# A change to a kernel

A Trainium2 kernel in raw Bass. Each change is traced through the code before it is run; then its result is given, and at the end why.

## The inputs

From the reference program:

~~~python
D_MODEL = 2048
BATCH = 1
SEQ = 256
DEPTH = 1
DEC_BATCH = 8
DEC_SEQ = 8
PAST_LEN = 2048
PAGE_SIZE = 128
CONV_W = D_MODEL // 4
NSA_W = D_MODEL // 2
MLSTM_W = D_MODEL // 4
MIX_W = CONV_W + NSA_W + MLSTM_W
CONV_K = 3
HEAD_DIM = 64
NSA_HEADS = NSA_W // HEAD_DIM
NSA_KV_HEADS = 4
NSA_GROUP = NSA_HEADS // NSA_KV_HEADS
CMP_STRIDE = 16
CMP_BLOCK = 2 * CMP_STRIDE
SEL_BLOCK = 64
SEL_TOPN = 16
WINDOW = 512
SEL_QBLOCK = 64
WIN_QBLOCK = 128
MLSTM_HEADS = 4
MLSTM_DH = MLSTM_W // MLSTM_HEADS
MLSTM_CHUNK = 64
PEER_HEADS = 8
PEER_NKEYS = 128
PEER_EXPERTS = PEER_NKEYS * PEER_NKEYS
PEER_DKEY = 256
PEER_TOPK = 16
PEER_TBLOCK = 128
RMS_EPS = 1e-6
MASK_BIG = 1e9
SPLIT_SIZES = (CONV_W, CONV_W, CONV_W, NSA_W, 6 * NSA_KV_HEADS * HEAD_DIM, 3 * NSA_HEADS,
               MLSTM_W, MLSTM_W, MLSTM_W, MLSTM_W, MLSTM_HEADS, MLSTM_HEADS)
IN_COLS = sum(SPLIT_SIZES)
kernel_name = 'hymba_conv_nsa_mlstm_peer_step'
~~~

The reference program's inputs, by name, type and shape:

~~~text
x_prompt: float32 [1, 256, 2048]
x_sample: float32 [8, 8, 2048]
cache_nsa_kv: float32 [1, 160, 128, 4, 4, 64]
state_win_kv: float32 [1, 8, 512, 2, 4, 64]
state_conv: float32 [1, 8, 2, 512]
state_mlstm_C: float32 [1, 8, 4, 128, 128]
state_mlstm_n: float32 [1, 8, 4, 128]
state_mlstm_m: float32 [1, 8, 4]
page_table: int32 [8, 16]
norm1_g: float32 [1, 2048]
w_in: float32 [1, 2048, 6200]
conv_w: float32 [1, 3, 512]
mlstm_gate_b: float32 [1, 2, 4]
mlstm_norm_g: float32 [1, 512]
w_out: float32 [1, 2048, 2048]
norm2_g: float32 [1, 2048]
peer_wq: float32 [1, 2048, 2048]
peer_subkeys: float32 [1, 8, 2, 128, 128]
peer_u: float32 [1, 16384, 2048]
peer_v: float32 [1, 16384, 2048]
final_norm_g: float32 [2048]
~~~

## The kernel

This version passes the check below. Parts that the changes do not touch are left out, as marked.

~~~python
from contextlib import ExitStack
import numpy as np
import concourse.bass as bass
from concourse import mybir
F32 = mybir.dt.float32
I32 = mybir.dt.int32
BF16 = mybir.dt.bfloat16
U32 = mybir.dt.uint32
ALU = mybir.AluOpType
ACT = mybir.ActivationFunctionType
AX = mybir.AxisListType.X
P = 128
D = 2048
SEQ, DEC_B, DEC_S = 256, 8, 8
# ... lines 15 to 20 left out
MH, DH = 4, 128
PH, NKEY, TOPK = 8, 128, 16
# ... lines 23 to 33 left out
ZC = 6200
TILES = 3
ROWS = [128, 128, 64]
KT = D // P
TOK = SEQ + DEC_B * DEC_S
WC = 512
NFULL = ZC // WC
# ... lines 41 to 47 stand in the diff
    parts = {}
    parts["ident"] = np.eye(P)
    parts["ones"] = np.ones((P, P))
# ... lines 51 to 87 left out
        if self.i is not None and sem in self.per:
            return self.i * self.per[sem] + (self.base.get(sem, 0) + self.n.get(sem, 0))
        return self.n.get(sem, 0)
    def sig(self, ins, sem, amount=1):
        assert self.i is None or sem in self.per, "a semaphore without a count for this loop"
# ... lines 93 to 107 left out
def bc(ap, shape):
    return ap.to_broadcast(shape)
def hybrid_step(nc, at, ncol, const, x_prompt, x_sample, cache_nsa_kv, state_win_kv, state_conv, state_mlstm_C,
                state_mlstm_n, state_mlstm_m, page_table, norm1_g, w_in, conv_w, mlstm_gate_b, mlstm_norm_g,
# ... lines 112 to 118 stand in the diff
        CONST = 0
        SMALL = CONST + ncol
        R_BUF = SMALL + 1500
        R_H = R_BUF + NBUF * D
        R_ACC = R_H + 2 * D
        R_PROD = R_ACC + D
        R_X = R_PROD + D // 2
        R_XT = R_X + D
        R_Y = R_XT + D
        R_SKT = R_Y + D
        R_RING = R_SKT + D
        R_Z = R_RING + NSLOT * KS * WC
        R_TEMP = R_Z + 2 * ZC
        ARENA = 53200
        arena = ctx.enter_context(nc.sbuf_tensor("arena", [P, ARENA], F32))
        def mem(start, cols):
            assert start + cols <= ARENA
            return arena[:, start:start + cols]
        def mem3(start, a, b):
            return mem(start, a * b).rearrange("p (a b) -> p a b", a=a)
        KONST = mem(CONST, ncol)
        X, XT, Y = mem(R_X, D), mem3(R_XT, KT, P), mem(R_Y, D)
        QP = mem3(R_Y, 16, P)
        RING = mem(R_RING, NSLOT * KS * WC).rearrange("p (s k n) -> p s k n", s=NSLOT, k=KS)
# ... lines 143 to 148 stand in the diff
        H = [mem(R_H, D), mem(R_H + D, D), mem(R_H, D)]
        ACC = mem(R_ACC, D)
        PROD = mem(R_PROD, D // 2).bitcast(BF16)
        PP = mem(R_RING, 2048).rearrange("p (u g n) -> p u g n", u=2, g=4)
        PPT = mem3(R_RING + 2048, 2, 512)
        PCM, PCT = mem(R_RING + 3072, 256), mem(R_RING + 3328, 256)
        VBD = mem3(R_RING + 3584, 2, 512)
        KC = mem3(R_RING + 4608, 2, 16)
# ... lines 157 to 190 left out
        XSQ = mem(R_TEMP + 3584, D)
# ... lines 192 to 203 left out
        G1T, G2T, GB = small(KT), small(KT), small(8)
        ss, rstd = small(4), small(4)
# ... lines 206 to 220 left out
        ps = ctx.enter_context(nc.psum_tensor("ps", [P, 8, 512], F32))
        ld_const, ld_x, ld_small, ld_pt = sem("ld_const"), sem("x_in"), sem("ld_small"), sem("ld_page_table")
        v_own, a_own, a_xn, v_set = sem("vector_step_done"), sem("x_ss"), sem("x_scaled"), sem("places_set")
        v_rstd1, t_x, v_xt = sem("rstd1_ready"), sem("x_transposed"), sem("xt_stored")
# ... lines 225 to 230 stand in the diff
        v_qb, t_cmp, a_cmp, t_kt, a_kt = sem("qb_ready"), sem("cmp_kv_done"), sem("cmp_kv_stored"), sem("keys_transposed"), sem("keys_stored")
        t_wins, t_small, t_sel = sem("win_scores_done"), sem("cmp_new_scores_done"), sem("sel_scores_done")
# ... lines 233 to 246 left out
        v_bm, t_ml, v_wl, a_wl, v_decd, t_decb, v_kw, t_c, v_c, st_c = (
# ... lines 248 to 253 left out
        ld_g2, ld_gf, ld_sk, t_sk, v_sk, t_qp, a_qp, t_sc, a_sc = (
            sem("norm2_g_in"), sem("final_g_in"), sem("subkeys_in"), sem("subkeys_transposed"), sem("subkeys_t_stored"), sem("peer_q_done"),
            sem("peer_q_stored"), sem("key_scores_done"), sem("key_scores_stored"))
        v_cd, a_cd, v_route, v_acc0 = sem("candidates_shifted"), sem("gates_exp"), sem("routes_ready"), sem("peer_sum_starts")
# ... lines 258 to 264 left out
        YM = CONV_W + NSA_W
        UNITS = [(br, kv) for br in (1, 2) for kv in range(KVH)]
# ... lines 267 to 272 stand in the diff
        AT_ROWS, AT_STATE, AT_OUT, AT_WQ = [None, 5, 4], [None, None, 5], [None, 6, 6], [None, 7, 7]
        def w_part(w, c, part):
            return w[0].rearrange("(k p) n -> p k n", p=P)[:, KS * part:KS * part + KS, bass.ts(c, WC)]
        def sample_nsa(pe):
            ident, comp = k_("ident"), k_("compress")
            pe.sem_inc(t_pv, 7)
            with pe.Fori(0, DEC_B) as b:
# ... lines 280 to 323 left out
                def turn(n):
                    bank = 4 + n % 2
# ... lines 326 to 366 left out
        def prompt_nsa(pe, t):
            ident, comp = k_("ident"), k_("compress")
# ... lines 369 to 402 left out
            for n, (br, kv) in enumerate(UNITS):
# ... lines 404 to 413 left out
                for g in range(GRP):
                    for kt in range(t + 1):
                        o = ZKV + 512 * br + 256 + kv * 64
                        last = nc.tensor.matmul(ps[:, 6 + n % 2, g * 64:g * 64 + 64], PPT[:, kt, g * P:g * P + P],
                                                Z[kt][:, o:o + 64], start=(kt == 0), stop=(kt == t))
                last.then_inc(t_uv, 1)
        @block.sync
        def _(sp):
            sp.dma_start(KONST, const).then_inc(ld_const, 16)
            sp.dma_start(GB, mlstm_gate_b.rearrange("a b h -> a (b h)").to_broadcast([P, 8])).then_inc(ld_small, 16)
            sp.dma_start(PT_ROW[0:1, :], page_table.rearrange("(a b) g -> a (b g)", a=1)).then_inc(ld_pt, 16)
            x_rows = [x_prompt[0, 0:P], x_prompt[0, P:SEQ], x_sample.rearrange("b s d -> (b s) d")]
# ... lines 426 to 452 stand in the diff
                    sp.dma_start(p_rows[0, 0, q].rearrange("p a h d -> p (a h d)"), kv[:, 0:1024]).then_inc(st_out, 16)
                    sp.dma_start(p_win[0, 0, q].rearrange("p a h d -> p (a h d)"), kv[:, 1024:1536]).then_inc(st_out, 16)
                else:
                    sp.dma_start(new_kv, kv).then_inc(st_kv, 16)
                    sp.dma_start(s_rows[0].rearrange("b s a h d -> (b s) (a h d)"), kv[:, 0:1024]).then_inc(st_out, 16)
# ... lines 458 to 460 left out
                    def pages(b, part, done):
                        for g in range(NPAGE):
                            page = sp.value_load(PT_ROW[0:1, bass.ds(b * NPAGE + g, 1)], min_val=0, max_val=159)
                            sp.dma_start(PAGES[g][:, part], cache_nsa_kv[0].rearrange("g p a h d -> g p (a h d)")[bass.ds(page, 1)]
                                         .rearrange("g p n -> (g p) n")[:, part]).then_inc(done, 16)
# ... lines 466 to 503 left out
                if t < 2:
                    sp.dma_start(ext[2 + P * t:2 + P * t + P], u).then_inc(st_u, 16)
                    sp.wait_ge(st_u, 32 + 16 * t)
                    if t == 1:
                        sp.dma_start(p_conv[0, 0], ext[256:258]).then_inc(st_out, 16)
                    for j, o in ((0, ZQ + 512), (1, CH)):
                        sp.dma_start(Z[t][:, o:o + 512], ext[P * t + j:P * t + j + P]).then_inc(ld_u, 16)
                else:
# ... lines 512 to 514 left out
                    sp.dma_start(s_conv[0], ext[:, 8:10]).then_inc(st_out, 16)
                    for j, o in ((0, ZQ + 512), (1, CH)):
                        sp.dma_start(Z[t][r, o:o + 512], ext[:, j:j + 8]).then_inc(ld_u, 16)
                if t < 2:
                    sp.wait_ge(v_uy, NU * t + NU)
                for n in range(4):
                    sp.dma_start(RING[:, n], w_part(w_out, 0, n)).then_inc(w_slot[n], 16)
                if t == 1:
                    for h in range(MH):
                        sp.wait_ge(v_c, h + 1)
                        sp.dma_start(p_C[0, 0, h], CP).then_inc(st_c, 16)
                    sp.wait_ge(v_no, 1)
                    sp.dma_start(p_n[0, 0], N32[32:36]).then_inc(st_out, 16)
                    sp.dma_start(p_m[0], MNEW[0:1, 1]).then_inc(st_out, 16)
                if t == 2:
                    sp.dma_start(N32[0:32], state_mlstm_n[0].rearrange("b h d -> (b h) d")).then_inc(ld_m, 16)
                    sp.dma_start(M0B[0:8], state_mlstm_m[0]).then_inc(ld_m, 16)
                    for n in range(2 * MH):
                        h = n % MH
                        if 1 <= n <= MH:
                            sp.wait_ge(t_num, 2 * MH + n)
# ... lines 536 to 538 left out
                        if n >= MH:
                            sp.wait_ge(v_c, n + 1)
                            sp.dma_start(s_C[0].rearrange("b h d e -> h d b e")[h], MC).then_inc(st_c, 16)
                    sp.wait_ge(v_no, 2)
                    sp.dma_start(s_n[0].rearrange("b h d -> (b h) d"), N32[0:32]).then_inc(st_out, 16)
                    for b in range(DEC_B):
                        sp.dma_start(s_m[0, b:b + 1], MNEW[8 * b:8 * b + 1, 2]).then_inc(st_out, 16)
# ... lines 546 to 554 stand in the diff
                                 state_win_kv[0].rearrange("b w a h d -> b w (a h d)")[:, 8:WIN]).then_inc(st_out, 16)
                    sp.dma_start(s_win[0].rearrange("b w a h d -> b w (a h d)")[:, WIN - 8:WIN],
                                 new_kv.rearrange("(b s) n -> b s n", s=8)[:, :, 1024:1536]).then_inc(st_out, 16)
                if t:
                    sp.wait_ge(v_x2, t)
                    sp.dma_start(x2_rows[t - 1], ACC).then_inc(st_x2, 16)
            sp.wait_ge(v_route, TILES)
            sp.dma_start(GFB, final_norm_g.rearrange("(a n) -> a n", a=1).to_broadcast([P, D])).then_inc(ld_gf, 16)
            sp.wait_ge(st_x2, 32)
            for t in range(2):
                sp.dma_start(X2[:, t], x2_rows[t]).then_inc(ld_x2, 16)
            for t in range(TILES):
                sp.wait_ge(v_out, t + 1)
                out = y_prompt[0, P * t:P * t + P] if t < 2 else y_sample.rearrange("b s d -> (b s) d")
                sp.dma_start(out, (X2[:, t] if t < 2 else ACC)[rows(t)]).then_inc(st_out, 16)
            sp.wait_ge(st_c, 16 * 2 * MH)
            sp.wait_ge(st_out, 16 * 23)
        @block.tensor
# ... lines 573 to 609 stand in the diff
                    if n % 4 == 3:
                        last.then_inc(t_qk, 1)
                def mlstm_qk():
                    for n, o in ((0, ZMQ), (1, ZMK)):
                        for h in range(MH):
                            last = nc.tensor.transpose(ps[:, 3 + 2 * n, h * P:h * P + r], z[0:r, o + h * P:o + h * P + P], ident[0:r, 0:r])
# ... lines 616 to 664 left out
                if t:
                    pe.wait_ge(v_bm, t)
                    pe.wait_ge(v_hn, MH * t + MH)
# ... lines 668 to 673 left out
                    for h in range(MH):
                        n_c = MH * (t - 1) + h
                        pe.wait_ge(v_kw, n_c + 1)
                        if h:
                            pe.wait_ge(v_c, n_c)
# ... lines 679 to 688 left out
                    pe.wait_ge(v_c, MH * t)
                    nc.tensor.transpose(ps[0:36, 0, 0:128], NO, ident).then_inc(t_no, 1)
                    pe.wait_ge(v_no, t)
                pe.wait_ge(v_y, t + 1)
                pe.wait_ge(v_hn, MH * t + MH)
                transposed(t, Y, t_y)
                for c in range(4):
# ... lines 696 to 702 stand in the diff
                        last.then_inc(w_used, 1)
                if t == 0:
                    pe.wait_ge(ld_sk, 16)
                    for j in range(4):
                        for q in range(4):
                            last = nc.tensor.transpose(ps[:, j, q * P:q * P + P], SK[:, 4 * j + q], ident)
# ... lines 709 to 713 left out
                for c in range(4):
                    if c >= 2:
                        pe.wait_ge(a_qp, 16 * t + 4 * c - 4)
# ... lines 717 to 723 stand in the diff
                                                        start=(s == 0 and k == 0), stop=(s == 3 and k == KS - 1))
                        last.then_inc(w_used, 1)
# ... lines 726 to 728 left out
                        last = nc.tensor.matmul(ps[0:r, j, q * P:q * P + P], QP[:, 4 * j + q, 0:r], SKT[:, 4 * j + q], start=True, stop=True)
                    last.then_inc(t_sc, 1)
# ... lines 731 to 758 stand in the diff
                    for bank, out in ((3, MQT[:, :, 0:m]), (5, MKT[:, :, P * (t % 2):P * (t % 2) + m])):
                        act.wait_ge(t_mt, 2 * t + 1 + bank // 5)
                        nc.scalar.copy(out, ps[:, bank].rearrange("p (h n) -> p h n", h=MH)[:, :, 0:m]).then_inc(a_mt, 1)
                if t < 2:
                    mlstm_qk()
                    act.wait_ge(v_pcm, t + 1)
                    nc.scalar.activation(PCM, PCM, ACT.Exp, scale=SCALE).then_inc(a_pce, 1)
                    def unit_exp(n):
                        act.wait_ge(v_um, NU * t + n + 1)
                        for g in range(GRP):
                            row = PP[:, n % 2, g, 0:(t + 1) * P]
                            nc.scalar.activation(row, row, ACT.Exp, bias=pmx[:, n % 2, g:g + 1], scale=SCALE,
                                                 accum_out=psm[:, n % 2, g:g + 1]).then_inc(a_ue, 1)
                    unit_exp(0)
                    for n in range(NU):
                        act.wait_ge(t_uv, NU * t + n) if NU * t + n else None
                        for kt in range(t + 1):
                            act.wait_ge(t_ut, UT0[t] + (t + 1) * n + kt + 1)
                            nc.scalar.copy(PPT[:, kt], ps[:, 4 + kt, :]).then_inc(a_ut, 1)
# ... lines 778 to 781 left out
                else:
                    with act.Fori(0, DEC_B // 2) as bb:
                        for x in range(2):
# ... lines 785 to 789 left out
                            nc.scalar.copy(CK.rearrange("p a b -> p (a b)"), ps[:, 6, 0:256]).then_inc(a_cmp, 1)
                            nc.scalar.copy(CV, ps[:, 6, 256:512]).then_inc(a_cmp, 1)
                            def keys(g):
# ... lines 793 to 797 left out
                                bank = (4, 2)[g % 2]
# ... lines 799 to 811 left out
                            nc.scalar.activation(PC[:, 0:127], PC[:, 0:127], ACT.Exp, bias=smx[:, 0:1], scale=SCALE,
                                                 accum_out=ssum[:, 0:1]).then_inc(a_p, 1)
# ... lines 814 to 827 left out
                nc.scalar.activation(MT2[r, t], MT2[r, t], ACT.Exp, scale=-1.0).then_inc(a_mf, 1)
# ... lines 829 to 831 left out
                for h in range(MH):
                    act.wait_ge(v_md, MH * t + h + 1)
                    nc.scalar.activation(MW[r, 0:w], MD[r, 0:w], ACT.Exp, bias=MT1[r, t, h:h + 1]).then_inc(a_mw, 1)
                    nc.scalar.activation(EX[r, 0:1 + t // 2], EX[r, 0:1 + t // 2], ACT.Exp).then_inc(a_mw, 1)
                    act.wait_ge(t_mwt, MH * t + h + 1)
                    nc.scalar.copy(MWT[r, 0:w], ps[r, 2, 0:w]).then_inc(a_mwt, 1)
# ... lines 838 to 849 left out
                nc.scalar.activation(SSQ[r, t], SSQ[r, t], ACT.Sqrt).then_inc(a_ssq, 1)
                for j in range(4):
                    act.wait_ge(t_y, 4 * t + j + 1)
                    nc.scalar.copy(XT[:, 4 * j:4 * j + 4, 0:m], ps[:, j].rearrange("p (q n) -> p q n", q=4)[:, :, 0:m]).then_inc(a_yt, 1)
# ... lines 854 to 856 left out
                nc.scalar.activation(Y[r], X[r], ACT.Square, accum_out=ss[r, 1:2]).then_inc(a_ss2, 1)
                act.wait_ge(v_ss2, 2 * t + 1)
                nc.scalar.activation(rstd[r, 1:2], ss[r, 1:2], ACT.Sqrt).then_inc(a_ss2, 1)
                act.wait_ge(v_ss2, 2 * t + 2)
                nc.scalar.activation(H[t][r], X[r], ACT.Copy, scale=rstd[r, 1:2]).then_inc(a_h, 1)
                for k in range(KT):
                    if k % 4 == 0:
# ... lines 864 to 870 stand in the diff
                        gelu_exp(PH * (t - 1) + AT_WQ[t])
                for j in range(4):
                    act.wait_ge(t_sc, 4 * t + j + 1)
                    nc.scalar.copy(SC[r, 4 * j:4 * j + 4], ps[r, j].rearrange("p (q n) -> p q n", q=4)).then_inc(a_sc, 1)
                act.wait_ge(v_cd, t + 1)
                nc.scalar.activation(GG[r, t % 2], GG[r, t % 2], ACT.Exp).then_inc(a_cd, 1)
            def final_norm(t):
                x2 = X2[:, t] if t < 2 else ACC
                nc.scalar.activation(JUNK[t % 2][rows(t)], x2[rows(t)], ACT.Square, accum_out=ss[rows(t), t:t + 1]).then_inc(a_ss3, 1)
                act.wait_ge(v_ss3, t + 1)
                nc.scalar.activation(rstd[rows(t), t:t + 1], ss[rows(t), t:t + 1], ACT.Sqrt).then_inc(a_ss3, 1)
# ... lines 882 to 890 left out
        def _(dve):
# ... lines 892 to 897 left out
            def expert_steps(i, t, first, last):
                r = slice(0, P)
                for n in range(first, last):
                    dve.wait_ge(g_in[n % NBUF], i * 128 + (16 * (n // NBUF) + 16))
                    if n < 16:
                        nc.vector.tensor_tensor_reduce(out=PROD[r], in0=BUF[r, n % NBUF], in1=H[t][r], scale=1.0, scalar=0.0, op0=ALU.mult,
                                                       op1=ALU.add, accum_out=DOTS[r, n:n + 1]).then_inc(g_used, 1)
# ... lines 905 to 918 left out
            def first_mean(t):
                dve.wait_ge(a_own, 2 * t + 1)
                nc.vector.tensor_scalar(ss[rows(t), 0:1], ss[rows(t), 0:1], 1.0 / D, EPS, ALU.mult, ALU.add).then_inc(v_rstd1, 1)
            def first_rstd(t):
                dve.wait_ge(a_own, 2 * t + 2)
                nc.vector.reciprocal(rstd[rows(t), 0:1], rstd[rows(t), 0:1]).then_inc(v_rstd1, 1)
# ... lines 925 to 957 left out
            def best(r, vals, idx, src, work, n):
                for first in (True, False):
# ... lines 960 to 963 left out
                    for i in range(n):
                        ins = nc.vector.max_index(idx[r, i, k], vals[r, i, k], (src if first else work)[r, i])
                        if first:
                            ins = nc.vector.match_replace(work[r, i], vals[r, i, k], src[r, i], NEG)
                    own(ins)
            dve.wait_ge(ld_const, 16)
            own(nc.vector.memset(GE1, 0.0))
            own(nc.vector.memset(NO, 0.0))
# ... lines 972 to 986 stand in the diff
                for bank in range(2):
                    dve.wait_ge(t_qk, 3 * t + bank + 1)
                    for e in range(2):
                        for x in range(2):
                            nc.vector.tensor_copy(qt[64 * e:64 * e + 64, 4 * bank:4 * bank + 4].rearrange("p (m x) n -> p x m n", x=2)[:, x, :, 0:m],
                                                  ps[64 * x:64 * x + 64, bank].rearrange("p (e m n) -> p e m n", e=2, m=2)[:, e, :, 0:m]
                                                  ).then_inc(v_qk, 1)
                dve.wait_ge(t_qk, 3 * t + 3)
                if t < 2:
                    nc.vector.tensor_copy(mem3(R_TEMP + 1024, 4, SEQ)[:, :, P * t:P * t + P], ps[:, 2].rearrange("p (i n) -> p i n", i=4)).then_inc(v_qk, 1)
# ... lines 997 to 1002 left out
                if t < 2:
                    for u in range(t + 1):
                        nc.vector.tensor_copy(CREP[:, u].rearrange("p (h c) -> p h c", c=16),
                                              bc(k_("compress")[:, 120 - 8 * u:136 - 8 * u].unsqueeze(1), [P, 8, 16])).then_inc(v_crep, 1)
                    dve.wait_ge(a_z, 13 * t + 17)
                    if t == 0:
                        own(nc.vector.memset(ZERO2, 0.0))
                    dve.sem_inc(v_u, 1)
# ... lines 1011 to 1013 left out
                    for o in range(2):
                        for v in range(2):
                            nc.vector.tensor_tensor(VBD[:, o, 256 * v:256 * v + 256].rearrange("p (g d) -> p g d", g=GRP),
                                                    bc(ps[:, 6, (2 * o + v) * 64:(2 * o + v) * 64 + 64].unsqueeze(1), [P, GRP, HD]),
                                                    bc(k_("headmask")[:, 4 * v:4 * v + 4].unsqueeze(2), [P, GRP, HD]), ALU.mult).then_inc(v_pck, 1)
# ... lines 1019 to 1025 left out
                    nc.vector.tensor_tensor(s3, s3, bc(cmx.unsqueeze(2), [P, HEADS, 16]), ALU.subtract).then_inc(v_pcm, 1)
                    dve.wait_ge(a_pce, t + 1)
                    nc.vector.tensor_tensor(s3, s3, bc(k_("cmpone%d" % t).unsqueeze(1), [P, HEADS, 16]), ALU.mult).then_inc(v_pcp, 1)
                    dve.wait_ge(v_pcp, t + 1)
                    own(nc.vector.reduce_sum(csm, s3, AX))
                    own(nc.vector.tensor_scalar(csm, csm, 1e-30, None, ALU.max))
                    own(nc.vector.reciprocal(csm, csm))
# ... lines 1033 to 1038 stand in the diff
                                                ps[:, 6 + o].rearrange("p (h d) -> p h d", d=HD),
                                                bc(csm[:, 8 * o:8 * o + 8].unsqueeze(2), [P, 8, HD]), ALU.mult).then_inc(v_pcy, 1)
                    def unit_mask(n):
# ... lines 1042 to 1044 left out
                        src = ps[:, 2 * (n % 2):2 * (n % 2) + 2].rearrange("p b (g n) -> p (b g) n", n=256)
# ... lines 1046 to 1157 left out
                for h in range(MH):
# ... lines 1159 to 1162 left out
                        ins = nc.vector.tensor_scalar(DG[r, n * P:n * P + m], k_("ident")[r, r], GLOG[r, u, h:h + 1], None, ALU.mult)
# ... lines 1164 to 1197 left out
                    own(nc.vector.tensor_tensor_reduce(out=HN[r], in0=yh, in1=yh, scale=1.0, scalar=0.0, op0=ALU.mult, op1=ALU.add,
                                                       accum_out=SSQ[r, t, h:h + 1]))
# ... lines 1200 to 1218 left out
                for h in range(MH if t else 0):
                    n_c = MH * (t - 1) + h
                    if t == 1:
# ... lines 1222 to 1229 left out
                        nc.vector.tensor_copy(CP, ps[:, 2, 0:P]).then_inc(v_c, 1)
                    else:
                        nc.vector.tensor_scalar(KW[r, 0], z[r, ZMK + h * DH:ZMK + h * DH + DH], WL[r, 2, h:h + 1], DH ** -0.5, ALU.mult, ALU.mult)
                        nc.vector.tensor_tensor(VB[r], bc(z[r, ZMV + h * DH:ZMV + h * DH + DH].unsqueeze(1), [m, DEC_B, DH]),
                                                bc(k_("batchmask")[r].unsqueeze(2), [m, DEC_B, DH]), ALU.mult).then_inc(v_kw, 1)
                        dve.wait_ge(ld_mc, 16 * (MH + h) + 16)
# ... lines 1236 to 1241 left out
                        nc.vector.tensor_tensor(MC, MC, ps[:, 3:5, :].rearrange("p j (b e) -> p (j b) e", e=DH), ALU.add).then_inc(v_c, 1)
# ... lines 1243 to 1252 left out
                y = y.rearrange("p (h e) -> p h e", h=MH)
                own(nc.vector.tensor_tensor(y, y, bc(SSQ[r, t].unsqueeze(2), [m, MH, DH]), ALU.mult))
                dve.sem_inc(v_y, 1)
                dve.wait_ge(ld_xr, 16 * t + 16)
# ... lines 1257 to 1263 stand in the diff
                    dve.sem_inc(v_x2, 1)
                if t == 0:
# ... lines 1266 to 1269 left out
                nc.vector.tensor_scalar(ss[r, 1:2], ss[r, 1:2], 1.0 / D, EPS, ALU.mult, ALU.add).then_inc(v_ss2, 1)
                dve.wait_ge(a_ss2, 2 * t + 2)
                nc.vector.reciprocal(rstd[r, 1:2], rstd[r, 1:2]).then_inc(v_ss2, 1)
# ... lines 1273 to 1275 left out
                if AT_WQ[t] is not None:
                    for quarter in range(4):
                        interleaved(t, AT_WQ[t], quarter)
                    dve.sem_inc(v_x2, 1)
# ... lines 1280 to 1283 left out
                nc.vector.tensor_copy(ACC[r], X[r]).then_inc(v_acc0, 1)
                dve.wait_ge(v_acc0, t + 1)
# ... lines 1286 to 1294 left out
                nc.vector.tensor_tensor(g, CVAL[r], bc(CVAL[r, :, 0:1], [m, PH, TOPK]), ALU.subtract).then_inc(v_cd, 1)
# ... lines 1296 to 1299 left out
                for c, rank, num in ((0, FHI, E1), (1, FLO, E2)):
                    oh = OH[r].rearrange("p (h k i) -> p h k i", h=PH, k=TOPK)
                    own(nc.vector.tensor_tensor(OH[r].rearrange("p (x i) -> p x i", i=TOPK), bc(k_("iota16")[r].unsqueeze(1), [m, 128, TOPK]),
                                                bc(rank[r].rearrange("p h k -> p (h k)").unsqueeze(2), [m, 128, TOPK]), ALU.is_equal))
                    own(nc.vector.tensor_tensor(oh, oh, bc(ti(c).unsqueeze(2), [m, PH, TOPK, TOPK]), ALU.mult))
                    own(nc.vector.reduce_sum(num[r].rearrange("p h k -> p (h k)"), OH[r].rearrange("p (x i) -> p x i", i=TOPK), AX))
                own(nc.vector.scalar_tensor_tensor(out=EIDX[r, t % 2], in0=E1[r].rearrange("p h k -> p (h k)"), scalar=float(NKEY),
                                                   in1=E2[r].rearrange("p h k -> p (h k)"), op0=ALU.mult, op1=ALU.add))
                if t == 2:
# ... lines 1309 to 1322 stand in the diff
                x2, c = (X2[:, t] if t < 2 else ACC)[rows(t)], slice(t, t + 1)
                dve.wait_ge(a_ss3, 2 * t + 1)
                nc.vector.tensor_scalar(ss[rows(t), c], ss[rows(t), c], 1.0 / D, EPS, ALU.mult, ALU.add).then_inc(v_ss3, 1)
                dve.wait_ge(a_ss3, 2 * t + 2)
                own(nc.vector.reciprocal(rstd[rows(t), c], rstd[rows(t), c]))
                nc.vector.scalar_tensor_tensor(out=x2, in0=x2, scalar=rstd[rows(t), c], in1=GFB[rows(t)], op0=ALU.mult, op1=ALU.mult).then_inc(v_out, 1)
# ... lines 1329 to 1333 left out
            nc.vector.tensor_tensor(ACC[rows(2)], ACC[rows(2)], X[rows(2)], ALU.add).then_inc(v_x2, 1)
            final_norm(2)
        @block.gpsimd
        def _(pool):
# ... lines 1338 to 1342 left out
            for t in range(TILES):
                pool.wait_ge(v_route, t + 1)
                with pool.Fori(t * (PH // 2), t * (PH // 2) + TURNS[t] // 2) as i:
                    for x in range(2):
                        pool.wait_ge(g_used, i * 64 + 32 * x + 1)
                        nc.gpsimd.tensor_copy(CUR[:, x], EIDX[:, t % 2, bass.ds((i * 2 + x - t * PH) * TOPK, TOPK)]).then_inc(p_cur, 1)
# ... lines 1349 to 1361 left out
def kernel(**inputs):
# ... lines 1363 to 1367 left out
    args = [nc.dram_tensor("in_const_dram", const.shape, F32, kind="ExternalInput").ap()]
    for name in _INS:
        a = np.ascontiguousarray(inputs[name])
        arrays["in_%s_dram" % name] = a
# ... lines 1372 to 1378 stand in the diff
    return tuple(r.results[0]["out_%s_dram" % name] for name, _ in _OUTS)
~~~

## The check

Each version is built for the chip and then run in the instruction-level simulator with its race detector on. The run must end, and the outputs must be finite and agree with the reference within bounds. A version can fail by a data race, a semaphore race, a deadlock, NaN or inf, wrong values, a read of memory that it has not written, or a refusal by the build. The simulator fills memory that was never written with NaN and refuses most reads of bytes that still belong to an earlier tile.

## Change 1, to the kernel above

~~~diff
--- before.py
+++ after.py
@@ -41,7 +41,7 @@
 TAIL = ZC - NFULL * WC
 NSLOT = 4
 KS = KT // NSLOT
-W_LOADS = 4 * (NFULL + 8)
+W_IN, W_REST = 4 * NFULL, 32
 NBUF = 4
 def constants():
     r = np.arange(P)
@@ -112,7 +112,7 @@
                 w_out, norm2_g, peer_wq, peer_subkeys, peer_u, peer_v, final_norm_g,
                 y_prompt, y_sample, p_rows, p_win, p_conv, p_C, p_n, p_m,
                 s_rows, s_win, s_conv, s_C, s_n, s_m,
-                new_kv, conv_ext, branch_out, x2_rows):
+                new_kv, conv_ext, branch_out, x2_rows, z_rows):
     with ExitStack() as ctx:
         def sem(name):
             return ctx.enter_context(nc.semaphore(name))
@@ -143,6 +143,8 @@
         TAILW = mem3(R_RING, KT, TAIL)
         Z = [mem(R_Z, ZC), mem(R_Z + ZC, ZC), mem(R_Z, ZC)]
         G2B = [z[:, 0:D] for z in Z]
+        XS, XTS = mem(R_Z + ZC, D), mem3(R_Y, KT, 64)
+        STAGE = mem3(R_Y + 1024, 2, WC)
         SKT = mem3(R_SKT, 16, P)
         SK = mem3(R_Z + ZC, 16, P)
         BUF = mem3(R_BUF, NBUF, D)
@@ -225,6 +227,7 @@
         w_slot = [sem("w_slot%d_in" % s) for s in range(NSLOT)]
         w_used, w_tail = sem("w_slot_used"), sem("w_tail_in")
         z_done, a_z = sem("z_product_done"), sem("z_stored")
+        ld_xs, a_zs, st_z, ld_z = sem("sample_x_in"), sem("sample_z_staged"), [sem("sample_z_stored%d" % n) for n in range(2)], sem("sample_z_in")
         st_kv, st_out = sem("new_kv_stored"), sem("outputs_stored")
         t_qk, v_qk = sem("qk_transposed"), sem("qkt_stored")
         pages_in, pv_in, win_in, vnew_in = sem("pages_in"), sem("page_values_in"), sem("window_in"), sem("new_values_in")
@@ -267,6 +270,7 @@
         NU = len(UNITS)
         UT0 = [0, NU]
         rows = lambda t: slice(0, ROWS[t])
+        W0, W1 = [0, W_IN + W_REST], [W_IN, 2 * W_IN + W_REST, 2 * W_IN + 2 * W_REST]
         TURNS = [PH, PH, PH // 2]
         GELU_CHUNKS = [[], [2, 6, 10], []]
         AT_NSA = [None, 3, 0]
@@ -426,27 +430,35 @@
             ext_rows = [conv_ext[0:258], conv_ext[0:258], conv_ext[258:338].rearrange("(b s) n -> b s n", s=10)]
             for t in range(TILES):
                 r = rows(t)
-                W0 = W_LOADS * t
-                if t:
-                    sp.wait_ge(v_acc0, t)
-                sp.dma_start(X[r], x_rows[t]).then_inc(ld_x, 16)
-                if t == 0:
-                    with nc.allow_non_contiguous_dma(reason="vectors laid along partitions"):
-                        sp.dma_start(G1T, norm1_g[0].rearrange("(k p) -> p k", p=P)).then_inc(ld_small, 16)
-                        sp.dma_start(G2T, norm2_g[0].rearrange("(k p) -> p k", p=P)).then_inc(ld_small, 16)
-                if t:
-                    sp.wait_ge(v_cd, t)
-                for s in range(NSLOT):
-                    sp.dma_start(RING[:, s], w_part(w_in, 0, s)).then_inc(w_slot[s], 16)
-                with sp.Fori(1, NFULL) as i:
+                if t < 2:
+                    if t:
+                        sp.wait_ge(v_acc0, 1)
+                    sp.dma_start(X[r], x_rows[t]).then_inc(ld_x, 16)
+                    if t:
+                        sp.dma_start(XS[rows(2)], x_rows[2]).then_inc(ld_xs, 16)
+                        sp.wait_ge(v_cd, 1)
+                    else:
+                        with nc.allow_non_contiguous_dma(reason="vectors laid along partitions"):
+                            sp.dma_start(G1T, norm1_g[0].rearrange("(k p) -> p k", p=P)).then_inc(ld_small, 16)
+                            sp.dma_start(G2T, norm2_g[0].rearrange("(k p) -> p k", p=P)).then_inc(ld_small, 16)
                     for s in range(NSLOT):
-                        sp.wait_ge(w_used, i * NSLOT + (W0 + s - 3))
-                        sp.dma_start(RING[:, s], w_part(w_in, i, s)).then_inc(w_slot[s], 16)
-                sp.wait_ge(w_used, W0 + 4 * NFULL - 3)
-                sp.dma_start(TAILW, w_in[0].rearrange("(k p) n -> p k n", p=P)[:, :, NFULL * WC:]).then_inc(w_tail, 16)
-                if t == 0:
-                    sp.dma_start(SK, peer_subkeys[0].rearrange("h c n d -> n (h c) d")).then_inc(ld_sk, 16)
-                sp.wait_ge(a_z, 13 * t + 17)
+                        sp.dma_start(RING[:, s], w_part(w_in, 0, s)).then_inc(w_slot[s], 16)
+                    with sp.Fori(1, NFULL) as i:
+                        for s in range(NSLOT):
+                            sp.wait_ge(w_used, i * NSLOT + (W0[t] + s - 3))
+                            sp.dma_start(RING[:, s], w_part(w_in, i, s)).then_inc(w_slot[s], 16)
+                    sp.wait_ge(w_used, W0[t] + 4 * NFULL - 3)
+                    sp.dma_start(TAILW, w_in[0].rearrange("(k p) n -> p k n", p=P)[:, :, NFULL * WC:]).then_inc(w_tail, 16)
+                    if t == 0:
+                        sp.dma_start(SK, peer_subkeys[0].rearrange("h c n d -> n (h c) d")).then_inc(ld_sk, 16)
+                    sp.wait_ge(a_z, 13 * t + 17)
+                else:
+                    sp.wait_ge(v_c, MH)
+                    sp.wait_ge(st_out, 16 * 7)
+                    sp.wait_ge(st_z[0], 16 * 7)
+                    sp.wait_ge(st_z[1], 16 * 6)
+                    sp.dma_start(Z[2][r], z_rows).then_inc(ld_z, 16)
+                    sp.wait_ge(ld_z, 16)
                 kv = Z[t][r, ZKV:ZKV + 1536]
                 if t < 2:
                     q = slice(P * t, P * t + P)
@@ -546,9 +558,9 @@
                 sp.wait_ge(v_y, t + 1)
                 sp.dma_start(X[r], x_rows[t]).then_inc(ld_xr, 16)
                 sp.dma_start(G2B[t], norm2_g.to_broadcast([P, D])).then_inc(ld_g2, 16)
-                for w, n0 in ((w_out, 4 * NFULL), (peer_wq, 4 * NFULL + 16)):
+                for w, n0 in ((w_out, 0), (peer_wq, 16)):
                     for n in range(4 if w is w_out else 0, 16):
-                        sp.wait_ge(w_used, W0 + n0 + n - 3)
+                        sp.wait_ge(w_used, W1[t] + n0 + n - 3)
                         sp.dma_start(RING[:, n % 4], w_part(w, n // 4, n % 4)).then_inc(w_slot[n % 4], 16)
                 if t == 2:
                     sp.dma_start(s_win[0].rearrange("b w a h d -> b w (a h d)")[:, 0:WIN - 8],
@@ -573,37 +585,50 @@
         def _(pe):
             ident, ones, comp = k_("ident"), k_("ones"), k_("compress")
             pe.wait_ge(ld_const, 16)
-            def transposed(t, src, done):
+            def transposed(t, src, done, bank=0):
                 r = ROWS[t]
                 for j in range(4):
                     for q in range(4):
                         k = 4 * j + q
-                        last = nc.tensor.transpose(ps[:, j, q * P:q * P + r], src[0:r, k * P:(k + 1) * P], ident[0:r, 0:r])
+                        last = nc.tensor.transpose(ps[:, bank + j, q * P:q * P + r], src[0:r, k * P:(k + 1) * P], ident[0:r, 0:r])
                     last.then_inc(done, 1)
             for t in range(TILES):
                 r = ROWS[t]
-                W0 = W_LOADS * t
                 z = Z[t]
                 if t:
                     pe.wait_ge(a_sc, 4 * t)
-                pe.wait_ge(a_xn, t + 1)
-                transposed(t, X, t_x)
-                pe.wait_ge(v_xt, 4 * t + 4)
-                with pe.Fori(0, NFULL // 4) as i:
-                    for c in range(4):
-                        pe.wait_ge(a_z, i * 4 + (13 * t + c + 1))
-                        for s in range(NSLOT):
-                            pe.wait_ge(w_slot[s], i * 64 + (16 * (W_LOADS // 4) * t + 16 * c + 16))
-                            for j in range(KS):
-                                k = KS * s + j
-                                last = nc.tensor.matmul(ps[0:r, 4 + c, :], XT[:, k, 0:r], RING[:, s, j, :], start=(k == 0), stop=(k == KT - 1))
-                            last.then_inc(w_used, 1)
-                pe.wait_ge(w_tail, 16 * t + 16)
-                pe.wait_ge(a_z, 13 * t + NFULL + 1)
-                for k in range(KT):
-                    last = nc.tensor.matmul(ps[0:r, 4, 0:TAIL], XT[:, k, 0:r], TAILW[:, k, :], start=(k == 0), stop=(k == KT - 1))
-                last.then_inc(z_done, 1)
-                pe.wait_ge(a_z, 13 * t + 17)
+                if t < 2:
+                    pe.wait_ge(a_xn, t + 1)
+                    transposed(t, X, t_x)
+                    if t:
+                        pe.wait_ge(a_xn, 3)
+                        transposed(2, XS, t_x, 4)
+                    pe.wait_ge(v_xt, (4, 12)[t])
+                    with pe.Fori(0, NFULL // 4) as i:
+                        for c in range(4):
+                            pe.wait_ge(a_z, i * 4 + (13 * t + c + 1))
+                            if t:
+                                pe.wait_ge(a_zs, i * 4 + (c + 1))
+                            for s in range(NSLOT):
+                                pe.wait_ge(w_slot[s], i * 64 + (4 * W0[t] + 16 * c + 16))
+                                for bank, lhs, m in ((4 + c, XT, P), (c, XTS, 64))[:t + 1]:
+                                    for j in range(KS):
+                                        k = KS * s + j
+                                        last = nc.tensor.matmul(ps[0:m, bank, :], lhs[:, k, 0:m], RING[:, s, j, :], start=(k == 0), stop=(k == KT - 1))
+                                last.then_inc(w_used, 1)
+                    pe.wait_ge(w_tail, 16 * t + 16)
+                    pe.wait_ge(a_z, 13 * t + NFULL + 1)
+                    if t:
+                        pe.wait_ge(a_zs, NFULL + 1)
+                    for bank, lhs, m in ((4, XT, P), (0, XTS, 64))[:t + 1]:
+                        for k in range(KT):
+                            last = nc.tensor.matmul(ps[0:m, bank, 0:TAIL], lhs[:, k, 0:m], TAILW[:, k, :], start=(k == 0), stop=(k == KT - 1))
+                    last.then_inc(z_done, 1)
+                    pe.wait_ge(a_z, 13 * t + 17)
+                    if t:
+                        pe.wait_ge(a_zs, 17)
+                else:
+                    pe.wait_ge(ld_z, 16)
                 for n in range(12):
                     o = ZQ + P * n if n < 8 else ZKV + 512 * (1 + (n - 8) // 2) + P * (n % 2)
                     last = nc.tensor.transpose(ps[:, n // 4, (n % 4) * P:(n % 4) * P + r], z[0:r, o:o + P], ident[0:r, 0:r])
@@ -696,7 +721,7 @@
                     for s in range(NSLOT):
                         if c == 0:
                             pe.wait_ge(a_yt, 4 * t + s + 1)
-                        pe.wait_ge(w_slot[s], 16 * ((W_LOADS // 4) * t + NFULL + c + 1))
+                        pe.wait_ge(w_slot[s], 4 * W1[t] + 16 * c + 16)
                         for j in range(KS):
                             k = KS * s + j
                             last = nc.tensor.matmul(ps[0:r, 4 + c, :], XT[:, k, 0:r], RING[:, s, j, :], start=(k == 0), stop=(k == KT - 1))
@@ -717,7 +742,7 @@
                     for s in range(NSLOT):
                         if c == 0:
                             pe.wait_ge(a_ht, 16 * t + 4 * s + 4)
-                        pe.wait_ge(w_slot[s], 16 * ((W_LOADS // 4) * t + NFULL + 4 + c + 1))
+                        pe.wait_ge(w_slot[s], 4 * W1[t] + 64 + 16 * c + 16)
                         for j in range(4):
                             for k in range(KS):
                                 last = nc.tensor.matmul(ps[:, 4 * ((c + 1) % 2) + j, 0:r], RING[:, s, k, j * P:j * P + P], XT[:, KS * s + k, 0:r],
@@ -731,28 +756,36 @@
         @block.scalar
         def _(act):
             act.sem_inc(a_z, 4)
+            act.sem_inc(a_zs, 4)
             def gelu_exp(i):
                 act.wait_ge(v_ge, i + 1)
                 nc.scalar.activation(GE1, GE1, ACT.Exp, scale=-GELU_C).then_inc(a_ge, 1)
             for t in range(TILES):
                 m, r, z = ROWS[t], rows(t), Z[t]
-                W0 = W_LOADS * t
-                act.wait_ge(ld_x, 16 * t + 16)
-                nc.scalar.activation(XSQ[r], X[r], ACT.Square, accum_out=ss[r, 0:1]).then_inc(a_own, 1)
-                act.wait_ge(v_rstd1, 2 * t + 1)
-                nc.scalar.activation(rstd[r, 0:1], ss[r, 0:1], ACT.Sqrt).then_inc(a_own, 1)
-                act.wait_ge(v_rstd1, 2 * t + 2)
-                nc.scalar.activation(X[r], X[r], ACT.Copy, scale=rstd[r, 0:1]).then_inc(a_xn, 1)
-                if t == 2:
-                    act.wait_ge(st_out, 16 * 7)
-                for c in range(NFULL):
-                    act.wait_ge(w_used, W0 + 4 * c + 4)
-                    nc.scalar.copy(z[r, c * WC:c * WC + WC], ps[r, 4 + c % 4, :]).then_inc(a_z, 1)
-                    if c in GELU_CHUNKS[t]:
-                        gelu_exp(PH * (t - 1) + GELU_CHUNKS[t].index(c))
-                act.wait_ge(z_done, t + 1)
-                nc.scalar.copy(z[r, NFULL * WC:ZC], ps[r, 4, 0:TAIL]).then_inc(a_z, 1)
-                act.wait_ge(a_z, 13 * t + 17)
+                for u, x in ([(0, X)], [(1, X), (2, XS)], [])[t]:
+                    act.wait_ge(ld_x, 16 * u + 16) if u < 2 else act.wait_ge(ld_xs, 16)
+                    nc.scalar.activation(XSQ[rows(u)], x[rows(u)], ACT.Square, accum_out=ss[rows(u), 0:1]).then_inc(a_own, 1)
+                    act.wait_ge(v_rstd1, 2 * u + 1)
+                    nc.scalar.activation(rstd[rows(u), 0:1], ss[rows(u), 0:1], ACT.Sqrt).then_inc(a_own, 1)
+                    act.wait_ge(v_rstd1, 2 * u + 2)
+                    nc.scalar.activation(x[rows(u)], x[rows(u)], ACT.Copy, scale=rstd[rows(u), 0:1]).then_inc(a_xn, 1)
+                    act.wait_ge(a_xn, u + 1)
+                if t < 2:
+                    for c in range(NFULL + 1):
+                        o, w = c * WC, WC if c < NFULL else TAIL
+                        act.wait_ge(w_used, W0[t] + 4 * c + 4) if c < NFULL else act.wait_ge(z_done, t + 1)
+                        nc.scalar.copy(z[r, o:o + w], ps[r, 4 + c % 4, 0:w]).then_inc(a_z, 1)
+                        if t:
+                            if c >= 2:
+                                act.wait_ge(st_z[c % 2], 16 * (c // 2))
+                            nc.scalar.copy(STAGE[rows(2), c % 2, 0:w], ps[rows(2), c % 4, 0:w]).then_inc(a_zs, 1)
+                            act.wait_ge(a_zs, c + 5)
+                            act.dma_start(z_rows[:, o:o + w], STAGE[rows(2), c % 2, 0:w]).then_inc(st_z[c % 2], 16)
+                        if c in GELU_CHUNKS[t]:
+                            gelu_exp(PH * (t - 1) + GELU_CHUNKS[t].index(c))
+                    act.wait_ge(a_z, 13 * t + 17)
+                else:
+                    act.wait_ge(ld_z, 16)
                 nc.scalar.activation(GATE[r], z[r, ZG:ZG + 48], ACT.Exp, scale=-1.0).then_inc(a_gate, 1)
                 nc.scalar.activation(z[r, ZMO:ZMO + 512], z[r, ZMO:ZMO + 512], ACT.Exp, scale=-1.0).then_inc(a_sig, 1)
                 def mlstm_qk():
@@ -864,7 +897,7 @@
                         act.wait_ge(t_h, 4 * t + k // 4 + 1)
                     nc.scalar.activation(XT[:, k, 0:m], ps[:, k // 4, (k % 4) * P:(k % 4) * P + m], ACT.Copy, scale=G2T[:, k:k + 1]).then_inc(a_ht, 1)
                 for c in range(4):
-                    act.wait_ge(w_used, W0 + 4 * NFULL + 16 + 4 * c + 4)
+                    act.wait_ge(w_used, W1[t] + 16 + 4 * c + 4)
                     for j in range(4):
                         nc.scalar.copy(QP[:, 4 * c + j, 0:m], ps[:, 4 * ((c + 1) % 2) + j, 0:m]).then_inc(a_qp, 1)
                     if AT_WQ[t] is not None and c == 1:
@@ -972,15 +1005,19 @@
             dve.sem_inc(g_used, NBUF)
             for t in range(TILES):
                 m, r, z = ROWS[t], rows(t), Z[t]
-                W0 = W_LOADS * t
                 if t == 0:
                     first_mean(0)
                     first_rstd(0)
-                dve.wait_ge(ld_small, 48)
-                for j in range(4):
-                    dve.wait_ge(t_x, 4 * t + j + 1)
-                    nc.vector.tensor_tensor(XT[:, 4 * j:4 * j + 4, 0:m], ps[:, j].rearrange("p (q n) -> p q n", q=4)[:, :, 0:m],
-                                            bc(G1T[:, 4 * j:4 * j + 4].unsqueeze(2), [P, 4, m]), ALU.mult).then_inc(v_xt, 1)
+                    dve.wait_ge(ld_small, 48)
+                if t == 1:
+                    first_mean(2)
+                    first_rstd(2)
+                for u, xt, bank in ([(0, XT, 0)], [(1, XT, 0), (2, XTS, 4)], [])[t]:
+                    n = ROWS[u]
+                    for j in range(4):
+                        dve.wait_ge(t_x, 4 * u + j + 1)
+                        nc.vector.tensor_tensor(xt[:, 4 * j:4 * j + 4, 0:n], ps[:, bank + j].rearrange("p (q n) -> p q n", q=4)[:, :, 0:n],
+                                                bc(G1T[:, 4 * j:4 * j + 4].unsqueeze(2), [P, 4, n]), ALU.mult).then_inc(v_xt, 1)
                 if GELU_CHUNKS[t]:
                     expert_loop(t - 1, 0, len(GELU_CHUNKS[t]))
                 qt = QTS if t == 2 else QT
@@ -1033,6 +1070,9 @@
                     own(nc.vector.tensor_tensor(csm, csm, gate[:, 0], ALU.mult))
                     dve.wait_ge(t_pct, t + 1)
                     nc.vector.tensor_copy(PCT, ps[:, 5, 0:256]).then_inc(v_pct, 1)
+                    if t:
+                        dve.wait_ge(st_z[0], 16 * 7)
+                        dve.wait_ge(st_z[1], 16 * 6)
                     for o in range(2):
                         dve.wait_ge(t_pcv, 2 * t + o + 1)
                         nc.vector.tensor_tensor(Y[:, YB + o * 512:YB + o * 512 + 512].rearrange("p (h d) -> p h d", d=HD),
@@ -1257,7 +1297,7 @@
                 for c in range(4):
                     if t:
                         interleaved(t, AT_OUT[t], c)
-                    dve.wait_ge(w_used, W0 + 4 * NFULL + 4 * c + 4)
+                    dve.wait_ge(w_used, W1[t] + 4 * c + 4)
                     x = X[r, c * WC:c * WC + WC]
                     nc.vector.tensor_tensor(x, x, ps[r, 4 + c, :], ALU.add).then_inc(v_x1, 1)
                 if t and AT_WQ[t] is None:
@@ -1309,14 +1349,14 @@
                     own(nc.vector.tensor_copy(EIDX[64:P, 0, 0:64], EIDX[r, 0, 64:P]))
                     own(nc.vector.tensor_copy(H[2][64:P], H[2][r]))
                 dve.sem_inc(v_route, 1)
-                if t < 2:
-                    first_mean(t + 1)
+                if t == 0:
+                    first_mean(1)
                 dve.wait_ge(a_cd, t + 1)
                 own(nc.vector.reduce_sum(GSUM[r], g, AX))
                 own(nc.vector.reciprocal(GSUM[r], GSUM[r]))
                 own(nc.vector.tensor_tensor(g, g, bc(GSUM[r].unsqueeze(2), [m, PH, TOPK]), ALU.mult))
-                if t < 2:
-                    first_rstd(t + 1)
+                if t == 0:
+                    first_rstd(1)
                 if t == 2:
                     own(nc.vector.tensor_copy(GG[64:P, 0, 0:64], GG[r, 0, 64:P]))
             def final_norm(t):
@@ -1372,7 +1412,7 @@
         args.append(nc.dram_tensor("in_%s_dram" % name, a.shape, mybir.dt.from_np(a.dtype), kind="ExternalInput").ap())
     for name, shape in _OUTS:
         args.append(nc.dram_tensor("out_%s_dram" % name, shape, F32, kind="ExternalOutput").ap())
-    for name, shape in (("new_kv", (64, 1536)), ("conv_ext", (340, 512)), ("branch_out", (3, 8, 8, 16, 64)), ("x2_rows", (3, 128, 2048))):
+    for name, shape in (("new_kv", (64, 1536)), ("conv_ext", (340, 512)), ("branch_out", (3, 8, 8, 16, 64)), ("x2_rows", (2, 128, 2048)), ("z_rows", (64, ZC))):
         args.append(nc.dram_tensor(name, shape, F32, kind="Internal").ap())
     hybrid_step(nc, at, const.shape[1], *args)
     r = _run(nc, [arrays], core_ids=[0])
~~~

### Trace

1. The hunks, in order.
- Constants: W_LOADS becomes W_IN = 48 and W_REST = 32. NFULL is 12 and TAIL is 56.
- z_rows is a new DRAM buffer, and x2_rows shrinks to 2 tiles.
- XS lies on Z[1] columns 0..2047, XTS on Y 0..1023, STAGE on Y 1024..2047.
- New semaphores: ld_xs, a_zs, st_z[0..1], ld_z.
- W0 = [0, 80] and W1 = [48, 128, 160].
- sync: tile 2 loses its X load, ring loads and the waits v_acc0 2, v_cd 2, a_z 43. It gains v_c, st_out, st_z and the z_rows load. The w_out and wq waits move to W1.
- tensor: tile 1 also transposes XS into banks 4..7 and projects it into banks 0..3. Tile 2 waits ld_z.
- scalar: the norm of XS, STAGE copies and ACT-queue DMAs.
- - vector: first_mean(2) and first_rstd(2) move to the start of tile 1, with XTS evacuation and st_z waits before Y writes. Other counts move to W1.

2. Do the weight counts still meet? Tiles 0 and 1 load 48 + 32 = 80 parts each, 20 per slot. At tile 1 the projection waits `i * 64 + (4 * W0[t] + 16 * c + 16)`: first 336 = 16·21, chunk 5 gives 416 = 16·26, chunk 11 gives 512 = 16·32. w_out follows at 4·128 + 16 = 528, which is load 33. Tile 2 starts at 640 + 16, load 41 of a slot. The w_used waits match: ACT at tile 1, chunk 11, waits 80 + 44 + 4 = 128. The counts agree.

3. Can XS overwrite something live? SK shares its address, but SK's transposes precede t_sk, the query matmuls and v_acc0 1, and sync waits v_acc0 1. ACT writes Z[1] chunk 0 only after w_used 84, which PE reaches after reading XS. `act.wait_ge(a_xn, u + 1)` orders the ss and rstd reuse. a_own runs 5 and 6 for u = 2, and v_rstd1 runs 5 and 6, in vector order. The printed accesses are ordered.

4. PSUM at tile 1. XS transposes enter banks 4..7 after a_sc 4; ACT, in order, has by then read the query results there. PE waits v_xt 12 = 4 + 4 + 4 before any matmul. Chunk n waits a_z >= 13 + n + 1 and a_zs >= n + 1, both starting with 4 credits: n = 0 passes at once, n = 5 needs a_zs 6 (chunks 0 and 1 stored), n = 11 needs 12 (chunks 0..7 stored). The tail reuses banks 4 and 0, needing 13, which is nine chunks. Each output stays within 512 fp32 and one bank, as the Trainium skill's PSUM page requires. No bank overlap.

5. STAGE. Chunk 2 waits st_z[0] 16, chunk 3 st_z[1] 16, chunk 12 st_z[0] 96; finals are 7·16 and 6·16. Each slot has its own semaphore and one DMA in flight, so 16-fold counts are unambiguous. `act.wait_ge(a_zs, c + 5)` covers the copy before its DMA. XTS is last read before z_done 2, and ACT's tail copy then brings a_z to 30. The vector engine waits st_z before writing Y[YB...]. That suspicion closes.

6. Is Z[2] loaded too early? It overlays Z[0], which tile 1 still uses as keys and state inputs. v_c >= 4 follows the fourth state update, after the NSA matmuls on PE. st_out 112 is 2 + 2 + p_conv + p_n + p_m = 7 transfers, so every prompt store has landed. z_rows is complete through both st_z counts. Sound. ACT and PE then wait ld_z.

7. What else hung on the removed tile-2 waits? Previously sync stood behind v_acc0 2, v_cd 2 and finally a_z 43, so that tile 1 routing and the tile 2 projection were over before anything after. Now sync leaves tile 1 after its last wq load, whose wait is w_used >= 128 + 16 + 15 - 3 = 156, and after v_x2 1. At that point four wq parts (157..160) may still be read from RING, and XT still feeds them. v_x2 1 comes before `tensor_copy(ACC[r], X[r]).then_inc(v_acc0, 1)` in vector order, so X may still be read. The key scores and the candidate stage before v_cd 2 also lie ahead.

8. v_c 4, st_out 112 and st_z concern events before the output projection of tile 1, and ld_z only the load that sync itself has just issued. None follows w_used 160, v_acc0 2 or v_cd 2. Sync can therefore reach `pages(b, part, done)` while tile 1's peer stage runs.

9. Where can PAGES lie? `sp.dma_start(PAGES[g][:, part], ...)` stages pages of 1024 columns; with PAST_LEN 2048 and PAGE_SIZE 128 there are 16, or 16384 columns if both parts keep their place. Free at tile 2 under the old order are X, XT, Y, RING (8192), Z[1] (6200) and TEMP. BUF, H and ACC serve the experts and SKT persists. Y + Z[1] is 8248, and TEMP starts at 45644 + ncol, leaving under 7556 - ncol, with ident and ones alone taking 256 from ncol. So a full set of pages practically must include RING, or else X or XT. Each of those is live in step 7.

10. Is there a later guard? PAGES' address, lines 458 to 460 and lines 466 to 503 are left out. `pe.sem_inc(t_pv, 7)` may credit a sync wait at PE's tile 2, which would close some page loads. Whether the first pages have such a wait is not printed; under the old order a_z 43 made none necessary. With no barrier inside the block, only a semaphore wait on sync could order these page loads after the other engines' accesses, so nothing else could save it.

11. Other hang check: a_z now ends at 30. The printed vector wait `13 * t + 17` stands under t < 2, so no printed line needs 43. x2_rows is indexed 0 and 1 only.

12. Forecast: projection, staging and Z reload look sound. The most probable fault is tile 2 page loads landing on tile 1's peer-stage buffers, since the waits that separated them went with the removed block. A hidden wait could still close it. A data race is the leading expectation, with a pass not far behind.

Verdict before the run: it fails with a data race (chance of passing: 45 in 100).

### Result

The version passed the check.

## Why change 1 passed

A near version failed with a semaphore race:

~~~text
SemaphoreRace: Activation (I-4476) waits for semaphore $101 x_in >= 32, which can be met by SP (I-181) (incremented it to 32) and also by SP (I-182) (incremented it to 48): on hardware the wait may pass after either.
~~~

From that version to this one (the hunks that bear on the fault; 2 others are left out):

~~~diff
--- before.py
+++ after.py
@@ -228,5 +228,5 @@
         w_used, w_tail = sem("w_slot_used"), sem("w_tail_in")
         z_done, a_z = sem("z_product_done"), sem("z_stored")
-        a_zs, st_z, ld_z = sem("sample_z_staged"), sem("sample_z_stored"), sem("sample_z_in")
+        ld_xs, a_zs, st_z, ld_z = sem("sample_x_in"), sem("sample_z_staged"), [sem("sample_z_stored%d" % n) for n in range(2)], sem("sample_z_in")
         st_kv, st_out = sem("new_kv_stored"), sem("outputs_stored")
         t_qk, v_qk = sem("qk_transposed"), sem("qkt_stored")
@@ -436,5 +436,5 @@
                     sp.dma_start(X[r], x_rows[t]).then_inc(ld_x, 16)
                     if t:
-                        sp.dma_start(XS[rows(2)], x_rows[2]).then_inc(ld_x, 16)
+                        sp.dma_start(XS[rows(2)], x_rows[2]).then_inc(ld_xs, 16)
                         sp.wait_ge(v_cd, 1)
                     else:
@@ -763,5 +764,5 @@
                 m, r, z = ROWS[t], rows(t), Z[t]
                 for u, x in ([(0, X)], [(1, X), (2, XS)], [])[t]:
-                    act.wait_ge(ld_x, 16 * u + 16)
+                    act.wait_ge(ld_x, 16 * u + 16) if u < 2 else act.wait_ge(ld_xs, 16)
                     nc.scalar.activation(XSQ[rows(u)], x[rows(u)], ACT.Square, accum_out=ss[rows(u), 0:1]).then_inc(a_own, 1)
                     act.wait_ge(v_rstd1, 2 * u + 1)
@@ -777,8 +778,8 @@
                         if t:
                             if c >= 2:
-                                act.wait_ge(st_z, 16 * (c - 1))
+                                act.wait_ge(st_z[c % 2], 16 * (c // 2))
                             nc.scalar.copy(STAGE[rows(2), c % 2, 0:w], ps[rows(2), c % 4, 0:w]).then_inc(a_zs, 1)
                             act.wait_ge(a_zs, c + 5)
-                            act.dma_start(z_rows[:, o:o + w], STAGE[rows(2), c % 2, 0:w]).then_inc(st_z, 16)
+                            act.dma_start(z_rows[:, o:o + w], STAGE[rows(2), c % 2, 0:w]).then_inc(st_z[c % 2], 16)
                         if c in GELU_CHUNKS[t]:
                             gelu_exp(PH * (t - 1) + GELU_CHUNKS[t].index(c))
~~~

The easiest break is the change's habit of putting two DMAs in flight at once. At tile 1, sync issues the X load and then `sp.dma_start(XS[rows(2)], x_rows[2])` with nothing between them. The near version counted both on `ld_x`, so ACT's wait for 32 could be met by I-181 (to 32) or by I-182 (to 48). That is the message's pair; it corresponds to the `16 * u + 16` wait at u = 1.

Here `act.wait_ge(ld_x, 16 * u + 16) if u < 2 else act.wait_ge(ld_xs, 16)` leaves each count one producer. The tile 1 X load reaches 32 alone. It cannot overlap the tile 0 load, since sync first waits `v_acc0` 1.

The staging stores had the same shape: two chunks in flight on one `st_z`, awaited with `16 * (c - 1)`. The message does not name them, and no run of that half alone is shown. With `st_z[c % 2]`, chunk 2 waits for chunk 0, chunk 3 for chunk 1, and chunk 12 waits for 96; seven and six stores end the counts.

The rule comes from the message, and the Trainium skill's DMA page agrees: a count shared by DMAs in flight can fill from the later one's early completions, so in-flight slots that are awaited one at a time each need their own semaphore, unless something else orders their increments.

On a chip. No chip run of this version is shown, and a pass in the simulator leaves that open.

The trace in hindsight. Step 7 holds: the ordering that it reports is lost at that point. The error starts at the end of step 8. Step 8 passes from sync being able to run ahead to "Sync can therefore reach `pages(b, part, done)`", and step 9 assigns PAGES to RING, or X or XT, by elimination, assuming both column parts keep separate places. No printed line gives PAGES an address, nor shows the page loads without a wait in front. Step 10 admits that, yet step 12 still makes it the leading fault. Removed waits alone do not show a data race: a wait in the lines left out may still order the page loads, and the printed code supplies no pair of accesses to the same bytes.

The actual hazard was only half visited. Step 5 recounts `st_z` correctly and closes it, with one DMA in flight per slot. Step 3 treats XS as a question of overlay and `rstd` reuse and never asks why its load has `ld_xs` apart from `ld_x`, although two adjacent loads in the diff show it. The suspected page-load race was not reported in the passing run. The counts in steps 2, 4, 5 and 6 recompute. Step 6's "every prompt store has landed" says too much, since the `p_C` stores count on `st_c` and not on `st_out`; those stores read `CP`, and the forecast did not rest on them.

To carry over. When a change issues a second DMA before the first has been awaited, check that no wait for a partial count on a shared semaphore can be met by the other; and do not forecast a race from a removed wait alone: look for two accesses to the same bytes (in PSUM, to one bank and quadrant) and for another wait that still orders them.
